# A change to a kernel

A Trainium2 kernel in raw Bass. Each change is traced through the code before it is run; then its result is given, and at the end why.

## The inputs

From the reference program:

~~~python
D_MODEL = 1024
BATCH = 1
SEQ = 512
DEPTH = 2
DEC_BATCH = 1
DEC_SEQ = 32
PAST_LEN = 512
CHUNK = 64
Q_BLOCK = 128
HEAD_DIM = 64
FOX_HEADS = 8
DIFF_HEADS = 4
RWKV_HEADS = 8
FOX_W = FOX_HEADS * HEAD_DIM
DIFF_W = DIFF_HEADS * 2 * HEAD_DIM
RWKV_W = RWKV_HEADS * HEAD_DIM
BRANCH_W = 512
N_BRANCH = 3
DECAY_LORA = 64
AAA_LORA = 64
GATE_LORA = 128
RWKV_IN = 3 * RWKV_W + DECAY_LORA + AAA_LORA + GATE_LORA
ROT_DIM = HEAD_DIM // 4
ROPE_THETA = 500000.0
N_MEM = 256
XATTN_HEADS = 4
XATTN_HEAD_DIM = 128
XATTN_W = XATTN_HEADS * XATTN_HEAD_DIM
FFN_HIDDEN = -(-8 * D_MODEL // (3 * 256)) * 256
IN_SPLITS = (FOX_W, FOX_W, FOX_W, FOX_HEADS, DIFF_W, DIFF_W, DIFF_W, RWKV_IN, N_BRANCH * D_MODEL)
IN_WIDTH = sum(IN_SPLITS)
RWKV_SPLITS = (RWKV_W, RWKV_W, RWKV_W, DECAY_LORA, AAA_LORA, GATE_LORA)
FORGET_BIAS_MEAN = 2.0
RMS_EPS = 1e-6
RWKV_GN_EPS = 64e-5
kernel_name = 'hybrid_fox_diff_rwkv7_stream_step'
~~~

The reference program's inputs, by name, type and shape:

~~~text
x_prompt: float32 [1, 512, 1024]
x_sample: float32 [1, 32, 1024]
mem_prompt: float32 [1, 256, 1024]
cache_fox_k: float32 [2, 1, 512, 8, 64]
cache_fox_v: float32 [2, 1, 512, 8, 64]
cache_fox_logf: float32 [2, 1, 512, 8]
cache_diff_k: float32 [2, 1, 512, 4, 2, 64]
cache_diff_v: float32 [2, 1, 512, 4, 128]
state_rwkv: float32 [2, 1, 8, 64, 64]
state_rwkv_shift: float32 [2, 1, 1792]
cache_mem_k: float32 [2, 1, 256, 4, 128]
cache_mem_v: float32 [2, 1, 256, 4, 128]
norm_mix_pre: float32 [2, 1024]
norm_mix_post: float32 [2, 1024]
w_in: float32 [2, 1024, 7944]
fox_forget_bias: float32 [2, 8]
diff_lambda: float32 [2, 4, 64]
diff_subln: float32 [2, 128]
rwkv_mu: float32 [2, 1792]
rwkv_w0: float32 [2, 512]
rwkv_w2: float32 [2, 64, 512]
rwkv_a0: float32 [2, 512]
rwkv_a2: float32 [2, 64, 512]
rwkv_g2: float32 [2, 128, 512]
rwkv_kk_scale: float32 [2, 512]
rwkv_ka: float32 [2, 512]
rwkv_rk: float32 [2, 8, 64]
rwkv_ln_gain: float32 [2, 512]
rwkv_ln_bias: float32 [2, 512]
w_branch: float32 [2, 3, 512, 1024]
w_out: float32 [2, 1024, 1024]
norm_x_pre: float32 [2, 1024]
norm_x_post: float32 [2, 1024]
norm_mem: float32 [2, 1024]
w_xq: float32 [2, 1024, 512]
w_xkv: float32 [2, 1024, 1024]
w_xo: float32 [2, 512, 1024]
norm_ffn_pre: float32 [2, 1024]
norm_ffn_post: float32 [2, 1024]
w_ffn_in: float32 [2, 1024, 5632]
w_ffn_out: float32 [2, 2816, 1024]
~~~

## The kernel

This version passes the check below. Parts that the changes do not touch are left out, as marked.

~~~python
from contextlib import ExitStack
import math
import numpy as np
import concourse.bass as bass
from concourse import mybir
F32 = mybir.dt.float32
BF16 = mybir.dt.bfloat16
F32R = mybir.dt.float32r
ACT = mybir.ActivationFunctionType
ALU = mybir.AluOpType
AX = mybir.AxisListType
ds = bass.ds
D_MODEL, SEQ, DEPTH, DEC_SEQ, PAST = 1024, 512, 2, 32, 512
CHUNK, HEAD_DIM, FOX_HEADS, DIFF_HEADS, RWKV_HEADS = 64, 64, 8, 4, 8
# ... lines 15 to 19 left out
P = 128
T = SEQ + DEC_SEQ
HT = T // 2
# ... lines 23 to 35 left out
FORGET_AT = 2
# ... lines 37 to 58 left out
R_FQ, R_FK, R_FV, R_DQ, R_DK, R_DV = (i * 512 for i in range(6))
# ... lines 60 to 72 left out
for _name, _w in (("norm_mix_pre", 8), ("norm_mix_post", 8), ("norm_x_pre", 8), ("norm_x_post", 8), ("norm_mem", 8),
                  ("norm_ffn_pre", 8), ("norm_ffn_post", 8), ("rwkv_mu", 14), ("rwkv_w0", 4), ("rwkv_a0", 4),
                  ("rwkv_kk_scale", 4), ("rwkv_ka", 4), ("rwkv_rk", 4), ("rwkv_ln_gain", 4), ("rwkv_ln_bias", 4),
                  ("diff_subln", 1), ("state_rwkv_shift", 14)):
# ... lines 77 to 85 stand in the diff
GROUP = 32
DIFF_TILES = (4, 0, 1, 2, 3)
RW_LOADS = 10
def constants():
# ... lines 90 to 93 left out
    put("ident", np.eye(P))
# ... lines 95 to 106 left out
    same = r // 16 == s // 16
# ... lines 108 to 123 left out
def build_program(nc, A, C_const, C_rope, O):
    (y_prompt, y_sample, p_fox_k, p_fox_v, p_fox_logf, p_diff_k, p_diff_v, p_state, p_shift, p_mem_k, p_mem_v,
# ... lines 126 to 132 stand in the diff
        def twins(name, shape):
# ... lines 134 to 139 stand in the diff
        hT, hTR = twins("hT", [P, KM, T])
        ring = sb("ring", [P, RING, 8, P])
        WHI = sb("WHI", [P, 2, 8, P], F32R)
        WLO = sb("WLO", [P, 2, 8, P], F32R)
        brT, brTR = twins("brT", [P, 12, T])
        CB = sb("CB", [P, NCONST])
        identb = sb("identb", [P, P], BF16)
        mfoxb = sb("mfoxb", [P, P], BF16)
# ... lines 148 to 152 left out
        lam4 = sb("lam4", [P, 4, HEAD_DIM])
        lamp = sb("lamp", [P, 2, HEAD_DIM])
        VR = sb("VR", [P, P])
        PLF = sb("PLF", [P, 4, 8])
# ... lines 157 to 163 stand in the diff
        def vec(name, i):
            return VT[:, _v[name] + i:_v[name] + i + 1]
        def bank_on(b):
            return PS[:, b:min(b + 2, 8), :].rearrange("p a n -> p (a n)")
# ... lines 168 to 175 left out
        def carver(start=0):
            at = [start]
            def carve(*dims, of=U):
# ... lines 179 to 185 stand in the diff
                return v.rearrange(f"p ({names}) -> p {names}", **{"abc"[i]: d for i, d in enumerate(dims)})
            return carve
        cv = carver(0)
        SQ, RS = cv(KM, T), cv(T)
        xtok = cv(5, D_MODEL)
        FOX_BUF = 2 * T + 2 * (T + PAST) + 2 * T + 2 * (4 + 9 + 5) * HEAD_DIM
        cv = carver(FOX_BUF)
        EST = cv(4, T)
        AF = cv(T)
# ... lines 195 to 214 stand in the diff
        ESTL = carver(NU - KM * T - 4 * HT)(4, HT)
        XHI, XLO = brTR[:, 0:KM, :], carver(max(PAST_IN, 2 * FOX_BUF))(KM, T, of=UR)
        RSI = carver(max(PAST_IN, 2 * FOX_BUF) + KM * T)(T)
        FG = carver(max(PAST_IN, 2 * FOX_BUF) + KM * T + T)(T)
        cv = carver(0)
        ROPE = cv(2, T)
        DTMP, DST = cv(T), cv(3, 8)
# ... lines 222 to 231 left out
        cv = carver(FOX_BUF + 2 * T + PAST + T + (4 + 9 + 5) * P)
# ... lines 233 to 239 left out
        LO = carver(3 * TP + 5 * TP + 9 * 4 * CHUNK + 36 * CHUNK * 2 + 18 * CHUNK)(12, T)
        cv = carver(0)
# ... lines 242 to 244 left out
        BE, KH = cv(9, CHUNK), cv(9, CHUNK)
# ... lines 246 to 260 left out
        cv = carver(KM * T + T)
        YT, YL = cv(KM, T), carver(KM * T + T)(KM, T, of=UR)
# ... lines 263 to 270 left out
        cv = carver(KM * T + T)
        MKV = cv(2, 2 * 512)
        CKT, CVT = cv(2, 512), cv(2, 512)
# ... lines 274 to 280 left out
        cv = carver(0)
        GH, GL = cv(KF, T, of=UR), cv(KF, T, of=UR)
        cv = carver(2 * KF * T)
# ... lines 284 to 289 left out
        cv = carver(KM * T + T)
# ... lines 291 to 302 left out
        est_stored, est_free = [sem(f"est_stored{i}") for i in range(4)], sem("est_free")
# ... lines 304 to 307 left out
        lf_step, lf_turned, lf_put, lf_stored, dc_ready = (
            sem(n) for n in ("lf_step", "lf_turned", "lf_put", "lf_stored", "dc_ready"))
        plf_loaded = sem("plf_loaded")
        fx_loaded = [[sem(f"fx_loaded{b}{h}") for h in range(2)] for b in range(2)]
        fx_stored = [sem("fx_stored0"), sem("fx_stored1")]
        fx_scaled, fx_scores, fx_max, fx_exp, fx_norm, fx_turned, fx_put, fx_out, fx_evac = (
# ... lines 314 to 327 left out
        rw_mm, rw_ev, rw_eva = ([sem(f"rw_{n}{g}") for g in range(3)] for n in ("mm", "ev", "eva"))
# ... lines 329 to 333 left out
        fx_rows, shift_stored, lo_w_loaded = (
            sem(n) for n in ("fx_rows", "shift_stored", "lo_w_loaded"))
# ... lines 336 to 353 left out
        def _(sp):
# ... lines 355 to 362 left out
            for l in range(DEPTH):
                n = [0]
                def unit(name, row, kn, col, use, width=P, branch=None):
                    pos = n[0] % RING
                    n[0] += 1
                    sp.wait_ge(*last_use[pos])
                    last_use[pos] = use
                    if branch is not None:
                        src = A[name][ds(l, 1), branch:branch + 1].rearrange("l i (k p) n -> p (l i k) n", p=P)
                    else:
                        src = A[name][ds(l, 1)].rearrange("l (k p) n -> p (l k) n", p=P)
                    sp.dma_start(ring[:, pos, 0:kn, 0:width],
                                 src[:, row:row + kn, col:col + width]).then_inc(slot_loaded[pos], 16)
                load = sp.dma_start
                def after_phase(k):
                    sp.wait_ge(bar, (l * NBAR + k + 1) * 4)
                def branch_loads():
                    def fox_loads(it):
                        g = l * 4 + it
# ... lines 382 to 402 stand in the diff
                        rows = lambda r: proj_d[ds(it * 256 + (r + P * h), P), :]
                        n = 8 + 2 * it + h
                        for i in range(2):
                            sp.wait_ge(late_stored[2 * n % 4 + i], 16 * (l * (N_LATE // 2) + n // 2 + 1))
                        sp.wait_ge(df_free[h], g + 1)
                        load(DQ[h], rows(R_DQ)).then_inc(s, 16)
                        load(DK[h][:, 0:T], rows(R_DK)).then_inc(s, 16)
                        load(DVR[h], rows(R_DV)).then_inc(s, 16)
                        load(DPK[h], A["cache_diff_k"][ds(l, 1), :, :, ds(it * 2 + h, 1), :, :]
# ... lines 412 to 417 left out
                    for it in range(FOX_HEADS // 2):
                        if it < 3:
                            fox_loads(it + 1)
                        else:
                            for h in range(2):
                                sp.wait_ge(fx_free[h], l * 4 + 5)
# ... lines 424 to 533 left out
        def _(pe):
# ... lines 535 to 649 left out
            for l in range(DEPTH):
# ... lines 651 to 674 left out
                for v in range(FORGET_AT + 1, N_IN):
# ... lines 676 to 685 left out
                    if v == FORGET_AT + 3:
# ... lines 687 to 689 left out
                        tr(PS[0:DEC_SEQ, 7, 32:40], AF[0:8, SEQ:T], ident[0:8, 0:8]).then_inc(lf_turned, 1)
                def late(s):
                    n, h, k0 = s // 4, s % 4 // 2, s % 2 * 4
                    v = V_LATE + n
                    if k0 == 0:
                        if h == 0:
                            pe.wait_ge(split_done, l * SPLITS + v + 2)
                        pe.wait_ge(late_evac, l * 2 * N_LATE + 2 * n + h + 1)
                    for k in range(k0, k0 + 4):
                        xhi, xlo = of_h_split(k)
                        whi, wlo = (w[:, v % 2, k, :] for w in (WHI, WLO))
                        for i, (w, x) in enumerate(((whi, xhi), (whi, xlo), (wlo, xhi))):
                            ins = mm(PS[:, 7, 0:HT], w, half(x, h), start=(k == 0 and i == 0), stop=(k == 7 and i == 2))
                    if k0 == 4:
                        ins.then_inc(late_done, 1)
                pe.wait_ge(lf_put, l + 1)
                late(0)
                pe.wait_ge(tile_freed_act, l * TILES + G_IN + N_IN + 4)
                pe.wait_ge(tile_freed_dve, l * TILES + G_IN + N_IN + 4)
                for it in range(FOX_HEADS // 2):
# ... lines 710 to 803 stand in the diff
                        s0 = 4 * 12 + 14 * (2 * it + h)
                        if (it, h) == (0, 0):
                            late(s0)
                        pe.wait_ge(df_loaded[h], (g + 1) * 16 * 5)
                        for i, src in enumerate((DQ[h], DK[h])):
# ... lines 809 to 819 left out
                            if i == 0 and (it, h) == (0, 0):
                                late(s0 + 1)
                                pe.wait_ge(fx_evac, l * 8 + 10)
# ... lines 823 to 945 left out
                for it in range(RWKV_HEADS // 4):
                    for p in range(2):
# ... lines 948 to 977 left out
                        def stage(s, gr):
# ... lines 979 to 989 left out
                            B, K, A, AR = (lambda c: BE[:, ch(c), :], lambda c: KH[:, ch(c), :],
# ... lines 991 to 1210 left out
        def _(act):
            def f(out, in_, func, **kw):
                return act.activation(out, in_, func, **kw)
            def copy(out, in_):
                return act.copy(out, in_)
# ... lines 1216 to 1264 left out
            for l in range(DEPTH):
# ... lines 1266 to 1278 left out
                for v, j in enumerate(IN_ORDER):
# ... lines 1280 to 1291 left out
                    else:
                        act.wait_ge(est_free, l * 12 + e + 1)
# ... lines 1294 to 1300 left out
                    if v == FORGET_AT + 4:
                        act.wait_ge(lf_turned, 2 * l + 2)
                        copy(LFT[:, 0:4, :].rearrange("p a b -> p (a b)"), PS[:, 7, 0:32])
                        copy(LFT[0:DEC_SEQ, 4, :], PS[0:DEC_SEQ, 7, 32:40])
                        act.drain().then_inc(lf_put, 1)
                def late_put(q):
                    act.wait_ge(late_free, l * 2 * N_LATE + q + 1)
                    act.wait_ge(late_done, l * 2 * N_LATE + q + 1)
                    copy(ESTL[:, q % 4, :], PS[:, 7, 0:HT]).then_inc(late_evac, 1)
                for it in range(FOX_HEADS // 2):
# ... lines 1311 to 1333 stand in the diff
                        i = FOX_TILES[k][1]
                        b = next_job()
# ... lines 1336 to 1353 stand in the diff
                        act.wait_ge(df_turned, g * 18 + 9 * h + 1)
                        copy(DVT[h][:, 0:4, :].rearrange("p a b -> p (a b)"), PS[:, 4, :]).then_inc(df_put, 1)
                        act.wait_ge(df_turned, g * 18 + 9 * h + 2)
                        copy(DK[h][:, T:T + PAST], PS[:, 5, :]).then_inc(df_put, 1)
                        q0 = 24 + 7 * (2 * it + h)
                        late_put(q0)
# ... lines 1360 to 1366 left out
                        for k in range(7):
                            if k < 5:
                                i = DIFF_TILES[k]
                                m, n = (P, (i + 1) * P) if i < 4 else (DEC_SEQ, T)
                                for c in range(2):
                                    act.wait_ge(df_max, g * 20 + 10 * h + 2 * k + c + 1)
                                    f(DPB[0:m, k % 3, c, 0:n], diff_scores(k, c)[0:m, 0:n], ACT.Exp,
                                      bias=DST[0:m, k % 3, c:c + 1], accum_out=DST[0:m, k % 3, 2 + c:3 + c])
# ... lines 1375 to 1420 left out
                for p in range(4):
                    for i in range(3):
                        j = 3 * p + i
                        act.wait_ge(lo_done, l * 12 + j + 1)
                        for s in range(2):
                            src, to = PS[:, 2 * (j % 3) + s, 0:HT], half(LO[:, 4 * i + p, :], s)
# ... lines 1427 to 1608 left out
        def _(dve):
# ... lines 1610 to 1723 left out
            ident = const("ident")
# ... lines 1725 to 1732 left out
            for l in range(DEPTH):
# ... lines 1734 to 1752 left out
                for v, j in enumerate(IN_ORDER):
# ... lines 1754 to 1764 left out
                    dve.wait_ge(est_free, l * 12 + e + 1)
# ... lines 1766 to 1775 left out
                    e += 1
# ... lines 1777 to 1784 stand in the diff
                        dve.wait_ge(plf_loaded, (l + 1) * 48)
                        tt(lamp[:, :, :], lam4[:, 0:4:2, :], lam4[:, 1:4:2, :], ALU.mult)
                        dve.drain()
                        dve.tensor_reduce(small[:, 12:14], lamp[:, :, :], AX.X, ALU.add)
# ... lines 1789 to 1791 left out
                        tt(small[:, 16:17], small[:, 15:16], small[:, 14:15], ALU.subtract)
# ... lines 1793 to 1800 left out
                    if v == FORGET_AT + 2:
                        dve.wait_ge(lf_turned, 2 * l + 1)
                        copy(LFX[0:8, T:T + PAST], PS[0:8, 6, :])
                        copy(LFX[0:8, 0:T], AF[0:8, :])
                        dve.drain()
                        dve.tensor_tensor_scan(DC[0:8, 0:SEQ], ones_row[:, 0:SEQ], LFX[0:8, 0:SEQ], 0.0, ALU.mult, ALU.add)
                    if v == FORGET_AT + 3:
                        dve.tensor_tensor_scan(DC[0:8, T:T + PAST], ones_row[:, 0:PAST], LFX[0:8, T:T + PAST], 0.0,
                                               ALU.mult, ALU.add)
                        dve.drain()
# ... lines 1811 to 1817 stand in the diff
                    split_unit(l, V_LATE + n + 2)
# ... lines 1819 to 1864 stand in the diff
                    for h in range(2):
                        for i, x in enumerate((DQ[h], DK[h])):
# ... lines 1867 to 2287 left out
        def _(pool):
            dma = pool.dma_start
            def wait(sem_, value):
                pool.wait_ge(sem_, value)
# ... lines 2292 to 2295 left out
            for l in range(DEPTH):
                for name, row in _v.items():
                    a = A[name][ds(l, 1)]
                    n = NVEC_OF[name]
                    if name == "rwkv_rk":
                        src = a.rearrange("l (r h) d -> (l r) (h d)", r=4)
                    elif name == "state_rwkv_shift":
                        src = a.rearrange("l b (r c) -> (l b r) c", c=P)
                    else:
                        src = a.rearrange("l (r c) -> (l r) c", c=P)
# ... lines 2306 to 2313 left out
                wait(vec_loaded, (l + 1) * 16 * 17)
                wait(plf_loaded, (l + 1) * 48)
                phase_end(pool, l, 0)
                def est_kept(e):
                    wait(est_stored[e % 4], 16 * (l * 3 + e // 4 + 1))
                    pool.sem_inc(est_free, 1)
                e = 0
                for v, j in enumerate(IN_ORDER):
                    if j is None:
                        continue
                    wait(tile_freed_act, l * TILES + G_IN + v + 5)
                    wait(tile_freed_dve, l * TILES + G_IN + v + 5)
                    dma(proj_d[j * P:(j + 1) * P, :], EST[:, e % 4, :]).then_inc(est_stored[e % 4], 16)
# ... lines 2327 to 2336 stand in the diff
                        dma(s_fox_logf[ds(l, 1)].rearrange("l b t h -> (l b t) h"), LFT[0:DEC_SEQ, 4, :]) \
                            .then_inc(lf_stored, 16)
                for e in (10, 11):
                    est_kept(e)
                def late_kept(q):
                    wait(late_stored[q % 4], 16 * (l * (N_LATE // 2) + q // 4 + 1))
                    pool.sem_inc(late_free, 1)
                def late_store(q):
                    wait(late_evac, l * 2 * N_LATE + q + 2)
                    r, h = (12 + LATE_ORDER[q // 2]) * P, q % 2
                    dma(proj_d[r:r + P, h * HT:(h + 1) * HT], ESTL[:, q % 4, :]).then_inc(late_stored[q % 4], 16)
                    if q >= 2:
# ... lines 2349 to 2366 stand in the diff
                    for h in range(2):
                        q0 = 24 + 7 * (2 * it + h)
                        late_store(q0)
                        wait(df_put, g * 18 + 9 * h + 4)
                        dma(p_diff_v[ds(l, 1), :, :, ds(it * 2 + h, 1), :]
                            .rearrange("l b (t p) h d -> p (l b t h) d", p=P), DVT[h][:, 0:4, :]) \
                            .then_inc(df_stored[h], 16)
                        dma(s_diff_v[ds(l, 1), :, :, ds(it * 2 + h, 1), :].rearrange("l b t h d -> (l b t h) d"),
                            DVT[h][0:DEC_SEQ, 4, :]).then_inc(df_stored[h], 16)
# ... lines 2376 to 2383 left out
                        wait(df_evac, g * 2 + h + 2)
                        wait(df_stored[h], (g + 1) * 64)
# ... lines 2386 to 2446 left out
            for b in range(5):
                pool.wait_ge(end_put, b + 1)
                to = y_prompt[0, b * P:(b + 1) * P, 0:512] if b < 4 else y_sample[0, :, 0:512]
# ... lines 2450 to 2463 left out
def kernel(**inputs):
# ... lines 2465 to 2475 left out
    for name, a in zip(("const", "rope"), constants()):
        arrays[f"in_{name}_dram"] = a
        tables.append(nc.dram_tensor(f"in_{name}_dram", a.shape, _mybir.dt.from_np(a.dtype), kind="ExternalInput").ap())
    outs = [nc.dram_tensor(f"out_{i}_dram", shape, _mybir.dt.float32, kind="ExternalOutput").ap()
            for i, shape in enumerate(_OUTS)]
# ... lines 2481 to 2483 left out
~~~

## The check

Each version is built for the chip and then run in the instruction-level simulator with its race detector on. The run must end, and the outputs must be finite and agree with the reference within bounds. A version can fail by a data race, a semaphore race, a deadlock, NaN or inf, wrong values, a read of memory that it has not written, or a refusal by the build. The simulator fills memory that was never written with NaN and refuses most reads of bytes that still belong to an earlier tile.

## Change 1, to the kernel above

~~~diff
--- before.py
+++ after.py
@@ -77,9 +77,14 @@
     _v[_name], NVEC_OF[_name] = _n, _w
     _n += _w
 NVEC = _n
-FOX_TILES = ((0, 0), (1, 0), (0, 4), (0, 1), (1, 1), (1, 4), (0, 2), (1, 2), (0, 3), (1, 3))
-FOX_SLOT = (0, 1, 4, 2, 3, 5, 0, 1, 2, 3)
-FOX_VALUES = {4: (0, 1), 7: (3, 4), 8: (2, 5), 10: (6, 7), 12: (8, 9)}
+FOX_TILES = ((0, 0), (1, 0), (None, 4), (0, 1), (1, 1), (0, 2), (1, 2), (0, 3), (1, 3))
+N_FT = len(FOX_TILES)
+FOX_BANK = (0, 1, 2, 0, 1, 2, 3, 0, 1)
+FOX_SLOT = (0, 1, 4, 2, 3, 0, 1, 2, 3)
+FOX_FIRST = 4
+FOX_JOBS = FOX_FIRST + N_FT
+PIECES = 3
+PIECES_IN = 9
 X_TILES = ((None, 4),) + tuple((h, i) for h in range(4) for i in range(4))
 N_XT = len(X_TILES)
 N_XTURN = 8 + N_XT
@@ -126,7 +131,7 @@
      s_fox_k, s_fox_v, s_fox_logf, s_diff_k, s_diff_v, s_state, s_shift) = O
     proj_d = nc.dram_tensor("proj_scratch", (R_END, T), F32).ap()
     gate_d = nc.dram_tensor("gate_scratch", (3 * D_MODEL, T), F32).ap()
-    dcum_d = nc.dram_tensor("dcum_scratch", (2, FOX_HEADS, T + PAST), F32).ap()
+    dcum_d = nc.dram_tensor("dcum_scratch", (PIECES, FOX_HEADS, T + PAST), BF16).ap()
     with ExitStack() as ctx:
         def sb(name, shape, dt=F32):
             return ctx.enter_context(nc.sbuf_tensor(name, shape, dt))
@@ -134,6 +139,8 @@
             at = -(-nc.sbuf_base // 32) * 32
             t = sb(name, shape)
             return t, nc.alloc_sbuf_tensor_at(name + "_r", shape, F32R, offset=at)
+        def short_twin(name, at, n):
+            return nc.alloc_sbuf_tensor_at(name + "_s", [P, n], BF16, offset=at)
         def sem(name):
             return ctx.enter_context(nc.semaphore(name))
         xT = sb("xT", [P, KM, T])
@@ -157,7 +164,9 @@
         WF = sb("WF", [P, KM, GROUP])
         GSEL = sb("GSEL", [P, 8])
         NU = 26000
+        U_AT = -(-nc.sbuf_base // 32) * 32
         U, UR = twins("U", [P, NU])
+        US = short_twin("U", U_AT, 2 * NU)
         PS = ctx.enter_context(nc.psum_tensor("PS", [P, 8, 512], F32))
         def const(name):
             return CB[:, _c[name][0]:_c[name][1]]
@@ -179,7 +188,7 @@
                 n = int(np.prod(dims))
                 v = of[:, at[0]:at[0] + n]
                 at[0] += n
-                assert at[0] <= NU, at[0]
+                assert at[0] <= (2 * NU if of is US else NU), at[0]
                 if len(dims) == 1:
                     return v
                 names = " ".join("abc"[:len(dims)])
@@ -195,20 +204,26 @@
         DC = cv(T + PAST)
         LFT = cv(5, 8)
         LFX = cv(T + PAST)
-        NDC = cv(T + PAST)
+        PIECES_AT = FOX_BUF + 5 * T + T + PAST + 40 + T + PAST
+        DCP = carver(2 * PIECES_AT)(PIECES, T + PAST, of=US)
+        cv(T + PAST)
         TZ = cv(2, T)
         ONES = cv(SEQ)
         PAST_IN = FOX_BUF + 5 * T + 3 * (T + PAST) + 40 + 2 * T + SEQ
         HH = carver(NU - KM * T)(KM, T, of=UR)
         cv = carver(0)
-        FQ, FK, FVR, FPK, FVT, FKT = ([], [], [], [], [], [])
-        for _ in range(2):
-            FQ.append(cv(2, T))
-            FK.append(cv(2, T + PAST))
-            FVR.append(cv(2, T))
-            FPK.append(cv(2, 4, HEAD_DIM))
-            FVT.append(cv(2, 9, HEAD_DIM))
-            FKT.append(cv(2, 5, HEAD_DIM))
+        FQ, FK, FVR, FPK, FVT, FKT, FDQ, FDK = ([], [], [], [], [], [], [], [])
+        for b in range(2):
+            cv = carver(b * FOX_BUF)
+            FQ.append(cv(T))
+            FK.append(cv(T + PAST))
+            FVR.append(cv(T))
+            FPK.append(cv(4, P))
+            FVT.append(cv(9, P))
+            FKT.append(cv(5, P))
+            cv = carver(2 * (b * FOX_BUF + 3 * T + PAST + (4 + 9 + 5) * P))
+            FDQ.append(cv(T, of=US))
+            FDK.append(cv(T + PAST, of=US))
         cv = carver(max(PAST_IN, 2 * FOX_BUF))
         FP, FPT = cv(3, T), cv(6, 5 * P)
         FST = cv(3, 4)
@@ -382,21 +397,24 @@
                         for r in range(3):
                             e = 3 * it + r
                             sp.wait_ge(est_stored[e % 4], 16 * (l * 3 + e // 4 + 1))
-                        sp.wait_ge(lf_stored, (l + 1) * 64)
+                        sp.wait_ge(lf_stored, (l + 1) * 48)
                         sp.wait_ge(fx_rows, l * 2 + min(it, 1) + 1)
+                        b = it % 2
+                        early, late_s = fx_loaded[b]
+                        rows = lambda r: proj_d[it * P + r:it * P + r + P, :]
+                        hd = lambda name: A[name][ds(l, 1), :, :, it * 2:it * 2 + 2, :] \
+                            .rearrange("l b (t p) h d -> p (l b t) (h d)", p=P)
                         for h in range(2):
-                            b, s = it % 2, fx_loaded[it % 2][h]
-                            rows = lambda r: proj_d[it * P + r + 64 * h:it * P + r + 64 * h + 64, :]
-                            hd = lambda name: A[name][ds(l, 1), :, :, it * 2 + h, :] \
-                                .rearrange("l b (t p) d -> p (l b t) d", p=P)
                             sp.wait_ge(fx_free[h], g + 1)
-                            load(FVR[b][0:64, h, :], rows(R_FV)).then_inc(s, 16)
-                            load(FK[b][0:64, h, 0:T], rows(R_FK)).then_inc(s, 16)
-                            load(FPK[b][:, h, :, :], hd("cache_fox_k")).then_inc(s, 16)
-                            load(FQ[b][0:64, h, :], rows(R_FQ)).then_inc(s, 16)
-                            load(FQ[b][64:65, h, :], dcum_d[0, it * 2 + h:it * 2 + h + 1, 0:T]).then_inc(s, 16)
-                            load(FK[b][65:66, h, :], dcum_d[1, it * 2 + h:it * 2 + h + 1, :]).then_inc(s, 16)
-                            load(FVT[b][:, h, 5:9, :], hd("cache_fox_v")).then_inc(s, 16)
+                        load(FVR[b], rows(R_FV)).then_inc(early, 16)
+                        load(FK[b][:, 0:T], rows(R_FK)).then_inc(early, 16)
+                        load(FQ[b], rows(R_FQ)).then_inc(late_s, 16)
+                        for h in range(2):
+                            r = 64 * h
+                            load(FDQ[b][r:r + PIECES, :], dcum_d[:, it * 2 + h, 0:T]).then_inc(late_s, 16)
+                            load(FDK[b][r + PIECES:r + 2 * PIECES, :], dcum_d[:, it * 2 + h, :]).then_inc(late_s, 16)
+                        load(FPK[b], hd("cache_fox_k")).then_inc(early, 16)
+                        load(FVT[b][:, 5:9, :], hd("cache_fox_v")).then_inc(early, 16)
                     def diff_loads(it, h):
                         g = l * 2 + it
                         s = df_loaded[h]
@@ -710,94 +728,125 @@
                     g = l * 4 + it
                     job = [0]
                     def put_bank():
-                        j = job[0]
+                        j = g * FOX_JOBS + job[0]
                         job[0] += 1
-                        pe.wait_ge(fx_put, g * 16 + j + 1)
+                        pe.wait_ge(fx_put, j + 1)
                         return PS[:, 4 + j % 2, :]
-                    def fox_prologue(h):
-                        pe.wait_ge(fx_loaded[it % 2][h], (l * 2 + it // 2 + 1) * 16 * 7)
+                    rows_of = [slice(64 * h, 64 * h + 64) for h in range(2)]
+                    pieces_of = [slice(64 * h, 64 * h + 2 * PIECES) for h in range(2)]
+                    q_all, k_all, d_q, d_k = FQ[it % 2], FK[it % 2], FDQ[it % 2], FDK[it % 2]
+                    def turned(src, n):
+                        b = put_bank()
+                        for t in range(n):
+                            ins = tr(b[:, t * P:(t + 1) * P], src(t), ident)
+                        ins.then_inc(fx_turned, 1)
+                    def fox_new_rows():
+                        pe.wait_ge(fx_loaded[it % 2][0], (l * 2 + it // 2 + 1) * 16 * 4)
+                        turned(lambda t: FVR[it % 2][:, t * P:(t + 1) * P], 4)
+                        turned(lambda t: k_all[:, t * P:(t + 1) * P], 4)
+                    def fox_past_rows():
+                        turned(lambda t: FPK[it % 2][:, t, :], 4)
+                        b = put_bank()
+                        tr(b[0:DEC_SEQ, 0:P], FVR[it % 2][:, SEQ:T], ident)
+                        tr(b[0:DEC_SEQ, P:2 * P], k_all[:, SEQ:T], ident).then_inc(fx_turned, 1)
+                    def fox_scores(k):
+                        i = FOX_TILES[k][1]
+                        n, q = (i + 1) * P, slice(i * P, (i + 1) * P)
+                        banks = [(FOX_BANK[k + h], rows_of[h], pieces_of[h]) for h in range(2)]
+                        for b, r, d in banks:
+                            mm(PS[:, b, 0:n], q_all[r, q], k_all[r, 0:n], start=True, stop=False)
+                        for b, r, d in banks:
+                            mm(PS[:, b, 0:n], d_q[d, q], d_k[d, 0:n], start=False, stop=False)
+                        for b, r, d in banks:
+                            mm(PS[:, b, n - P:n], identb[:, :], mfoxb[:, :], start=False, stop=True).then_inc(fx_scores, 1)
+                    def fox_sample_scores():
+                        pe.wait_ge(fx_put, g * FOX_JOBS + 2 + 1 + 2)
+                        pe.wait_ge(fx_evac, g * 2 + 2)
+                        outs = [(slice(32 * h, 32 * h + 32), rows_of[h], pieces_of[h]) for h in range(2)]
+                        for o, r, d in outs:
+                            mm(PS[o, 2, :], q_all[r, SEQ:T], k_all[r, T:T + PAST], start=True, stop=False)
+                        for o, r, d in outs:
+                            mm(PS[o, 3, 0:32], q_all[r, SEQ:T], k_all[r, SEQ:T], start=True, stop=False)
+                        for o, r, d in outs:
+                            mm(PS[o, 2, :], d_q[d, SEQ:T], d_k[d, T:T + PAST], start=False, stop=True)
+                        for o, r, d in outs:
+                            mm(PS[o, 3, 0:32], d_q[d, SEQ:T], d_k[d, SEQ:T], start=False, stop=False)
+                        for o, r, d in outs:
+                            ins = mm(PS[o, 3, 0:32], identb[0:32, 0:32], mfoxb[0:32, 0:32], start=False, stop=True)
+                        ins.then_inc(fx_scores, 1)
+                    def fox_turn(k):
+                        i = FOX_TILES[k][1]
+                        pe.wait_ge(fx_norm, g * N_FT + k + 1)
+                        if i < 4:
+                            turned(lambda t: FP[:, k % 3, t * P:(t + 1) * P], i + 1)
+                            return
                         b = put_bank()
                         for t in range(5):
                             w = P if t < 4 else DEC_SEQ
-                            ins = tr(b[0:w, t * 64:(t + 1) * 64], FVR[it % 2][0:64, h, t * P:t * P + w], ident[0:64, 0:64])
+                            ins = tr(b[0:w, t * 64:(t + 1) * 64], FP[0:64, k % 3, t * P:t * P + w], ident[0:64, 0:64])
                         ins.then_inc(fx_turned, 1)
-                        b = put_bank()
+                    def fox_values(k):
+                        i = FOX_TILES[k][1]
+                        pe.wait_ge(fx_put, g * FOX_JOBS + FOX_FIRST + k + 1 + 1 + 2)
+                        if i == 0:
+                            pe.wait_ge(fx_evac, g * 2 + 2)
+                        for t in range(i + 1):
+                            for h, r in enumerate(rows_of):
+                                ins = mm(PS[r, 6, i * P:(i + 1) * P], FVT[it % 2][:, t, r],
+                                         FPT[:, FOX_SLOT[k + h], t * P:(t + 1) * P], start=(t == 0), stop=(t == i))
+                        if i == 3:
+                            ins.then_inc(fx_out, 1)
+                    def fox_sample_values():
+                        pe.wait_ge(fx_put, g * FOX_JOBS + FOX_FIRST + 2 + 1 + 2)
+                        pe.wait_ge(fx_exp, g * N_FT + 7)
+                        pt = FPT[:, FOX_SLOT[2], :]
                         for t in range(5):
-                            w = P if t < 4 else DEC_SEQ
-                            ins = tr(b[0:w, t * 64:(t + 1) * 64], FK[it % 2][0:64, h, t * P:t * P + w], ident[0:64, 0:64])
-                        ins.then_inc(fx_turned, 1)
-                        b = put_bank()
-                        for t in range(4):
-                            ins = tr(b[0:64, t * P:(t + 1) * P], FPK[it % 2][:, h, t, :], ident)
-                        ins.then_inc(fx_turned, 1)
-                    def fox_scores(k):
-                        h, i = FOX_TILES[k]
-                        if i == 0:
-                            pe.wait_ge(fx_scaled, g * 2 + h + 1)
-                        if k >= 3:
-                            pe.wait_ge(fx_exp, g * 10 + k - 2)
-                        b = k % 3
-                        if i < 4:
-                            n = (i + 1) * P
-                            q = FQ[it % 2][0:66, h, i * P:(i + 1) * P]
-                            mm(PS[:, b, 0:n], q, FK[it % 2][0:66, h, 0:n], start=True, stop=False)
-                            ins = mm(PS[:, b, n - P:n], identb[:, :], mfoxb[:, :], start=False, stop=True)
-                        else:
-                            pe.wait_ge(fx_put, g * 16 + (3, 6)[h] + 2)
-                            pe.wait_ge(fx_evac, g * 2 + 2)
-                            q = FQ[it % 2][0:66, h, SEQ:T]
-                            mm(PS[0:32, b, :], q, FK[it % 2][0:66, h, T:T + PAST], start=True, stop=True)
-                            mm(PS[0:32, b + 1, 0:32], q, FK[it % 2][0:66, h, SEQ:T], start=True, stop=False)
-                            ins = mm(PS[0:32, b + 1, 0:32], identb[0:32, 0:32], mfoxb[0:32, 0:32], start=False,
-                                     stop=True)
-                        ins.then_inc(fx_scores, 1)
-                    def fox_turn(k):
-                        h, i = FOX_TILES[k]
-                        pe.wait_ge(fx_norm, g * 10 + k + 1)
-                        b = put_bank()
-                        if i < 4:
-                            for t in range(i + 1):
-                                ins = tr(b[:, t * P:(t + 1) * P], FP[:, k % 3, t * P:(t + 1) * P], ident)
-                        else:
-                            for t in range(5):
-                                w = P if t < 4 else DEC_SEQ
-                                ins = tr(b[0:w, t * 32:(t + 1) * 32], FP[0:32, k % 3, t * P:t * P + w],
-                                         ident[0:32, 0:32])
-                        ins.then_inc(fx_turned, 1)
-                    def fox_values(tiles):
-                        pe.wait_ge(fx_put, g * 16 + 6 + tiles[1] + 1 + 2)
-                        if tiles == (0, 1):
-                            pe.wait_ge(fx_evac, g * 2 + 2)
-                        i = FOX_TILES[tiles[0]][1]
-                        heads = [(h, slice(64 * h, 64 * h + 64), FPT[:, FOX_SLOT[k], :]) for h, k in enumerate(tiles)]
-                        if i < 4:
-                            for t in range(i + 1):
-                                for h, o, pt in heads:
-                                    ins = mm(PS[o, 6, i * P:(i + 1) * P], FVT[it % 2][:, h, t, :], pt[:, t * P:(t + 1) * P],
-                                             start=(t == 0), stop=(t == i))
-                        else:
-                            for t in range(4):
-                                for h, o, pt in heads:
-                                    mm(PS[o, 3, 64:96], FVT[it % 2][:, h, 5 + t, :], pt[:, t * 32:(t + 1) * 32],
-                                       start=(t == 0), stop=False)
-                            for h, o, pt in heads:
-                                ins = mm(PS[o, 3, 64:96], FVT[it % 2][0:32, h, 4, :], pt[0:32, 128:160], start=False,
-                                         stop=True)
-                        if tiles == (8, 9):
-                            ins.then_inc(fx_out, 1)
-                    for k in range(13):
-                        if k < 2:
-                            fox_prologue(k)
-                        if k < 10:
-                            fox_scores(k)
-                        if k in (10, 11):
-                            fox_turn(k - 2)
-                        if k < (12 if it else 11):
-                            late(12 * it + k + (0 if it else 1))
-                        if 2 <= k <= 9:
-                            fox_turn(k - 2)
-                        if k in FOX_VALUES:
-                            fox_values(FOX_VALUES[k])
+                            w, v = (P, 5 + t) if t < 4 else (DEC_SEQ, 4)
+                            for h, r in enumerate(rows_of):
+                                mm(PS[r, 3, 480:512], FVT[it % 2][0:w, v, r], pt[0:w, t * 64 + 32 * h:t * 64 + 32 * h + 32],
+                                   start=(t == 0), stop=(t == 4))
+                    def slice_of(m):
+                        late(12 * it + m - 1)
+                    fox_new_rows()
+                    pe.wait_ge(fx_scaled, g + 1)
+                    if it:
+                        pe.wait_ge(fx_exp, g * N_FT)
+                    fox_scores(0)
+                    if it:
+                        slice_of(1)
+                    fox_past_rows()
+                    slice_of(2)
+                    fox_sample_scores()
+                    fox_turn(0)
+                    slice_of(3)
+                    fox_turn(1)
+                    slice_of(4)
+                    pe.wait_ge(fx_exp, g * N_FT + 2)
+                    fox_scores(3)
+                    fox_values(0)
+                    fox_turn(2)
+                    slice_of(5)
+                    pe.wait_ge(fx_exp, g * N_FT + 3)
+                    fox_scores(5)
+                    slice_of(6)
+                    fox_turn(3)
+                    fox_turn(4)
+                    pe.wait_ge(fx_exp, g * N_FT + 5)
+                    fox_scores(7)
+                    slice_of(7)
+                    fox_turn(5)
+                    fox_values(3)
+                    slice_of(8)
+                    fox_turn(6)
+                    fox_sample_values()
+                    slice_of(9)
+                    fox_turn(7)
+                    slice_of(10)
+                    fox_turn(8)
+                    fox_values(5)
+                    slice_of(11)
+                    fox_values(7)
+                    slice_of(12)
                 for it in range(DIFF_HEADS // 2):
                     g = l * 2 + it
                     for h in range(2):
@@ -1311,23 +1360,25 @@
                     g = l * 4 + it
                     job = [0]
                     def next_job():
-                        j = job[0]
+                        j = g * FOX_JOBS + job[0]
                         job[0] += 1
-                        act.wait_ge(fx_turned, g * 16 + j + 1)
+                        act.wait_ge(fx_turned, j + 1)
                         return PS[:, 4 + j % 2, :]
-                    def fox_prologue(h):
-                        for to in (FVT, FKT):
-                            b = next_job()
-                            copy(to[it % 2][:, h, 0:4, :].rearrange("p a b -> p (a b)"), b[:, 0:256])
-                            copy(to[it % 2][0:DEC_SEQ, h, 4, :], b[0:DEC_SEQ, 256:320])
-                            act.drain().then_inc(fx_put, 1)
+                    def fox_new_put(to):
                         b = next_job()
-                        copy(FK[it % 2][0:64, h, T:T + PAST], b[0:64, :]).then_inc(fx_put, 1)
+                        copy(to[it % 2][:, 0:4, :].rearrange("p a b -> p (a b)"), b).then_inc(fx_put, 1)
+                    def fox_past_put():
+                        b = next_job()
+                        copy(FK[it % 2][:, T:T + PAST], b).then_inc(fx_put, 1)
+                        b = next_job()
+                        copy(FVT[it % 2][0:DEC_SEQ, 4, :], b[0:DEC_SEQ, 0:P])
+                        copy(FKT[it % 2][0:DEC_SEQ, 4, :], b[0:DEC_SEQ, P:2 * P])
+                        act.drain().then_inc(fx_put, 1)
                     def fox_exp(k):
                         i = FOX_TILES[k][1]
-                        act.wait_ge(fx_max, g * 10 + k + 1)
-                        m, n = (P, (i + 1) * P) if i < 4 else (DEC_SEQ, T)
-                        f(FP[0:m, k % 3, 0:n], bank_on(k % 3)[0:m, 0:n], ACT.Exp, bias=FST[0:m, k % 3, 0:1],
+                        act.wait_ge(fx_max, g * N_FT + k + 1)
+                        m, n = (P, (i + 1) * P) if i < 4 else (2 * DEC_SEQ, T)
+                        f(FP[0:m, k % 3, 0:n], bank_on(FOX_BANK[k])[0:m, 0:n], ACT.Exp, bias=FST[0:m, k % 3, 0:1],
                           accum_out=FST[0:m, k % 3, 1:2])
                         act.drain().then_inc(fx_exp, 1)
                     def fox_put(k):
@@ -1336,18 +1387,36 @@
                         if i < 4:
                             copy(FPT[:, FOX_SLOT[k], 0:(i + 1) * P], b[:, 0:(i + 1) * P]).then_inc(fx_put, 1)
                         else:
-                            copy(FPT[:, FOX_SLOT[k], 0:P], b[:, 0:P])
-                            copy(FPT[0:32, FOX_SLOT[k], P:P + 32], b[0:32, P:P + 32])
+                            copy(FPT[:, FOX_SLOT[k], 0:256], b[:, 0:256])
+                            copy(FPT[0:DEC_SEQ, FOX_SLOT[k], 256:320], b[0:DEC_SEQ, 256:320])
                             act.drain().then_inc(fx_put, 1)
-                    for k in range(12):
-                        if k < 2:
-                            fox_prologue(k)
-                        if k < 10:
-                            fox_exp(k)
-                        if k % 2 == (1 if it else 0):
-                            late_put(6 * it + k // 2)
-                        if k >= 2:
-                            fox_put(k - 2)
+                    fox_new_put(FVT)
+                    fox_new_put(FKT)
+                    fox_exp(0)
+                    fox_exp(1)
+                    fox_past_put()
+                    late_put(6 * it)
+                    fox_put(0)
+                    fox_exp(2)
+                    fox_put(1)
+                    late_put(6 * it + 1)
+                    fox_exp(3)
+                    fox_exp(4)
+                    fox_put(2)
+                    fox_exp(5)
+                    late_put(6 * it + 2)
+                    fox_put(3)
+                    fox_put(4)
+                    fox_exp(6)
+                    fox_exp(7)
+                    fox_put(5)
+                    fox_exp(8)
+                    late_put(6 * it + 3)
+                    fox_put(6)
+                    fox_put(7)
+                    late_put(6 * it + 4)
+                    fox_put(8)
+                    late_put(6 * it + 5)
                 for it in range(DIFF_HEADS // 2):
                     g = l * 2 + it
                     for h in range(2):
@@ -1777,8 +1846,8 @@
                     if v == 1:
                         split_unit(l, 4)
                     if v == 3:
-                        dve.memset(FQ[0][64:66, :, :], 1.0)
-                        dve.memset(FK[0][64:66, :, :], 1.0)
+                        dve.memset(FDQ[0], -1.0)
+                        dve.memset(FDK[0], 1.0)
                         dve.memset(ONES, 1.0)
                         dve.drain().then_inc(fx_rows, 1)
                     if v == 8:
@@ -1811,7 +1880,17 @@
                         dve.tensor_tensor_scan(DC[0:8, SEQ:T], ones_row[:, 0:DEC_SEQ], LFX[0:8, SEQ:T],
                                                DC[0:8, T + PAST - 1:T + PAST], ALU.mult, ALU.add)
                         dve.drain()
-                        ts(NDC[0:8, :], DC[0:8, :], -1.0, None, ALU.mult)
+                    if v == PIECES_IN:
+                        rest = LFX[0:8, :]
+                        copy(DCP[0:8, 0, :], DC[0:8, :])
+                        dve.drain()
+                        tt(rest, DC[0:8, :], DCP[0:8, 0, :], ALU.subtract)
+                        dve.drain()
+                        copy(DCP[0:8, 1, :], rest)
+                        dve.drain()
+                        tt(rest, rest, DCP[0:8, 1, :], ALU.subtract)
+                        dve.drain()
+                        copy(DCP[0:8, 2, :], rest)
                         dve.drain().then_inc(dc_ready, 1)
                 def late_split(n):
                     dve.wait_ge(late_done, l * 2 * N_LATE + 2 * n + 2)
@@ -1819,46 +1898,59 @@
                 for it in range(FOX_HEADS // 2):
                     g = l * 4 + it
                     def fox_max(k):
-                        h, i = FOX_TILES[k]
-                        m, n = (P, (i + 1) * P) if i < 4 else (DEC_SEQ, T)
-                        dve.wait_ge(fx_scores, g * 10 + k + 1)
-                        dve.tensor_reduce(FST[0:m, k % 3, 0:1], bank_on(k % 3)[0:m, 0:n], AX.X, ALU.max,
+                        i = FOX_TILES[k][1]
+                        m, n = (P, (i + 1) * P) if i < 4 else (2 * DEC_SEQ, T)
+                        dve.wait_ge(fx_scores, g * N_FT + k + 1)
+                        dve.tensor_reduce(FST[0:m, k % 3, 0:1], bank_on(FOX_BANK[k])[0:m, 0:n], AX.X, ALU.max,
                                           negate=True).then_inc(fx_max, 1)
                     def fox_norm(k):
-                        h, i = FOX_TILES[k]
-                        m, n = (P, (i + 1) * P) if i < 4 else (DEC_SEQ, T)
-                        dve.wait_ge(fx_exp, g * 10 + k + 1)
+                        i = FOX_TILES[k][1]
+                        m, n = (P, (i + 1) * P) if i < 4 else (2 * DEC_SEQ, T)
+                        dve.wait_ge(fx_exp, g * N_FT + k + 1)
                         dve.reciprocal(FST[0:m, k % 3, 2:3], FST[0:m, k % 3, 1:2])
                         dve.drain()
                         ts(FP[0:m, k % 3, 0:n], FP[0:m, k % 3, 0:n], FST[0:m, k % 3, 2:3], None, ALU.mult) \
                             .then_inc(fx_norm, 1)
-                    def fox_scale(h):
-                        dve.wait_ge(fx_loaded[it % 2][h], (l * 2 + it // 2 + 1) * 16 * 7)
-                        ts(FQ[it % 2][0:64, h, :], FQ[it % 2][0:64, h, :], HEAD_DIM ** -0.5, None, ALU.mult).then_inc(fx_scaled, 1)
+                    def fox_scale(it):
+                        dve.wait_ge(fx_loaded[it % 2][1], (l * 2 + it // 2 + 1) * 16 * 5)
+                        ts(FQ[it % 2], FQ[it % 2], HEAD_DIM ** -0.5, None, ALU.mult).then_inc(fx_scaled, 1)
                     def fox_evac():
                         dve.wait_ge(fx_out, g + 1)
                         copy(brT[:, it, 0:SEQ], PS[:, 6, :])
-                        copy(brT[:, it, SEQ:T], PS[:, 3, 64:96])
+                        copy(brT[:, it, SEQ:T], PS[:, 3, 480:512])
                         dve.drain().then_inc(fx_evac, 2)
-                    for k in range(11):
-                        if k < 2:
-                            fox_scale(k)
-                        if k < 10:
-                            fox_max(k)
-                        if k >= 1:
-                            fox_norm(k - 1)
-                        if k in (3, 8):
-                            late_split(3 * it + k // 8)
-                        if (it, k) == (0, 2):
-                            dve.wait_ge(est_free, l * 12 + 16)
-                            dve.wait_ge(lf_stored, (l + 1) * 64)
-                            dve.memset(FQ[1][64:66, :, :], 1.0)
-                        if it == 0 and k in (4, 5):
-                            dve.memset(FK[1][64:66, k - 4, :], 1.0)
-                        if (it, k) == (0, 5):
-                            dve.drain().then_inc(fx_rows, 1)
+                    if it == 0:
+                        fox_scale(0)
+                    fox_max(0)
+                    fox_max(1)
+                    fox_norm(0)
+                    fox_norm(1)
+                    fox_max(2)
+                    fox_norm(2)
+                    if it == 0:
+                        dve.wait_ge(est_free, l * 12 + 16)
+                        dve.wait_ge(lf_stored, (l + 1) * 48)
+                        dve.memset(FDQ[1], -1.0)
+                        dve.memset(FDK[1], 1.0)
+                        dve.drain().then_inc(fx_rows, 1)
+                    fox_max(3)
+                    fox_max(4)
+                    fox_norm(3)
+                    fox_norm(4)
+                    late_split(3 * it)
+                    fox_max(5)
+                    fox_max(6)
+                    fox_norm(5)
+                    fox_max(7)
+                    fox_norm(6)
+                    fox_max(8)
+                    fox_norm(7)
+                    fox_norm(8)
+                    late_split(3 * it + 1)
+                    if it < 3:
+                        fox_scale(it + 1)
+                    fox_evac()
                     late_split(3 * it + 2)
-                    fox_evac()
                 dve.wait_ge(rope_loaded, 16 * (l + 1))
                 for it in range(DIFF_HEADS // 2):
                     g = l * 2 + it
@@ -2327,10 +2419,9 @@
                     if e >= 2:
                         est_kept(e - 2)
                     e += 1
-                    if v == FORGET_AT + 5:
+                    if v == PIECES_IN + 1:
                         wait(dc_ready, l + 1)
-                        dma(dcum_d[0], DC[0:8, :]).then_inc(lf_stored, 16)
-                        dma(dcum_d[1], NDC[0:8, :]).then_inc(lf_stored, 16)
+                        dma(dcum_d.rearrange("i h t -> h i t"), DCP[0:8, :, :]).then_inc(lf_stored, 16)
                         wait(lf_put, l + 1)
                         dma(p_fox_logf[ds(l, 1)].rearrange("l b (t p) h -> p (l b t) h", p=P), LFT[:, 0:4, :]) \
                             .then_inc(lf_stored, 16)
@@ -2349,18 +2440,17 @@
                         late_kept(q - 2)
                 for it in range(FOX_HEADS // 2):
                     g = l * 4 + it
-                    for h in range(2):
-                        wait(fx_put, g * 16 + (3, 6)[h] + 2)
-                        for t, op, os_ in ((FVT, p_fox_v, s_fox_v), (FKT, p_fox_k, s_fox_k)):
-                            dma(op[ds(l, 1), :, :, it * 2 + h, :].rearrange("l b (t p) d -> p (l b t) d", p=P),
-                                t[it % 2][:, h, 0:4, :]).then_inc(fx_stored[h], 16)
-                            dma(os_[ds(l, 1), :, :, it * 2 + h, :].rearrange("l b t d -> (l b t) d"),
-                                t[it % 2][0:DEC_SEQ, h, 4, :]).then_inc(fx_stored[h], 16)
-                        for q in ((0, 1), (2, 3, 4, 5))[h]:
-                            late_store(6 * it + q)
+                    wait(fx_put, g * FOX_JOBS + FOX_FIRST + 2)
+                    for i, (t, op, os_) in enumerate(((FVT, p_fox_v, s_fox_v), (FKT, p_fox_k, s_fox_k))):
+                        dma(op[ds(l, 1), :, :, it * 2:it * 2 + 2, :].rearrange("l b (t p) h d -> p (l b t) (h d)", p=P),
+                            t[it % 2][:, 0:4, :]).then_inc(fx_stored[i], 16)
+                        dma(os_[ds(l, 1), :, :, it * 2:it * 2 + 2, :].rearrange("l b t h d -> (l b t) (h d)"),
+                            t[it % 2][0:DEC_SEQ, 4, :]).then_inc(fx_stored[i], 16)
+                    for q in range(6):
+                        late_store(6 * it + q)
                     for h in range(2):
                         wait(fx_evac, g * 2 + h + 3)
-                        wait(fx_stored[h], (g + 1) * 64)
+                        wait(fx_stored[h], (g + 1) * 32)
                         pool.sem_inc(fx_free[h], 1)
                 for it in range(DIFF_HEADS // 2):
                     g = l * 2 + it
~~~

### Trace

1. The diff, hunk by hunk.
- Tables: tiles go from 10 to 9, with one sample tile (k=2) for both heads; FOX_BANK, FOX_SLOT and FOX_JOBS=13 are set.
- dcum_d becomes bf16 (3,8,1056).
- short_twin and US give a bf16 alias of U; the carver bound is widened.
- DCP replaces NDC. FQ, FK, FVR, FPK, FVT and FKT hold both heads on 128 partitions, and FDQ and FDK are new.
- SP: loads are split over `early` and `late_s`; lf_stored drops from 64 to 48.
- PE: the fox loop is rewritten over banks 0-6 with late slices interleaved.
- ACT: the order of exps, puts and late_puts is rewritten.
- DVE: new memsets, three-piece split at v=9, new fox order.
- Pool: one dcum store at v=10, and fx_stored waits of 32.

2. Space. T=544, T+PAST=1056. One buffer is 544+1056+544+18*128 = 4448 words. FDQ (272) and FDK (528) end at 5248, below FOX_BUF = 6592. The US offset `2 * (b * FOX_BUF + 3 * T + PAST + (4 + 9 + 5) * P)` is 2*4448 for b=0, exactly at the end of FKT. U_AT uses the same rounding as twins, so the alias starts with U.

3. Does DCP overlap something? EST is 6592-8768, AF to 9312, DC to 10368, LFT to 10408, LFX to 11464. PIECES_AT = 6592+2720+1056+40+1056 = 11464, and DCP needs 1584 words, to 13048. Only 1056 are reserved, so piece 2 lies on TZ[0] (12520 onward). The printed lines show no TZ user. Piece 2 is written at v=9, after the scans of v=4 and 5; the users of TZ are left out, so this stays a small risk.

4. Buffer 1 over the input data. FDQ[1]/FDK[1] are 11040-11840, over LFX and DCP. The memset follows `dve.wait_ge(lf_stored, (l + 1) * 48)`: dcum, p_logf and s_logf are three DMAs of 16. FQ[1] over EST is covered by est_free l*12+16 before fx_rows. FVT[1] and FKT[1] over LFT are covered by the same 48.

5. Memset of FDQ[0] and FDK[0] at v=3 falls on RS (4352-4896) and the start of xtok. Both belong to the norm and load before the projections, and DVE has by then evacuated projected tiles. The norm lines are left out; nothing printed reads RS at v=3.

6. Decay arithmetic. FDQ is -1, with rows r..r+2 loaded with pieces; FDK is 1, with rows r+3..r+5 loaded. Six rows give sum(q pieces) - sum(k pieces) = DC_q - DC_k. The pieces are bf16(x), bf16(rest), bf16(rest), with a drain between each pair, so close to 24 bits survive. FQ is scaled but FDQ is not, as required. All 128 rows are initialised before use.

7. Load counts. `early` gets FVR, FK, FPK, FVT = 4, against `16 * 4`. `late_s` gets FQ plus 2*2 = 5, against `16 * 5`. DVE waits on late_s and PE follows through fx_scaled g+1. Refills need fx_free, so no later load can fill either count. The DMA shapes include [3,544], [3,1056], [128,4,128] and [32,128] on each side.

8. Jobs. PE order: 0 FVR, 1 FK, 2 FPK, 3 new sample rows, then turn k = job 4+k, with k rising 0..8; ACT takes them in the same order. The passing waits imply fx_put starts at 2; `j + 1` then means job j-2 is put. Global j keeps parity across the odd count 13: job 12 is bank 4, job 13 bank 5. values(7) waits for 13g+15, which is every put. sample_scores wants 5, so job 2, the past keys, is in.

9. Banks. k=0,1 in 0,1; k=2 in 2 with 3[0:32]; k=3,4 in 0,1 after exp 2; k=5,6 in 2,3 after exp 3; k=7,8 in 0,1 after exp 5. sample_values writes bank 3 at 480:512 after `fx_exp, g * N_FT + 7`, so exp(6), which reads bank 3 columns 0:384, is over. DVE reads it after fx_out; the next writer, sample_scores, waits fx_evac 2g+2. Bank 6 has the same guard in values(0).

10. FP, FPT and FST reuse. exp3 follows put0, exp4 put1, exp5 put2, exp8 put5. put5 overwrites slot 0 after turn(5), issued after values(0); the PSUM page says matmuls complete in program order. put7 on slot 2 follows turn(7), after values(3). DVE max(5) follows norm(2), max(8) follows norm(5).

11. Can the new order deadlock? Late slices for it=0: late(0) stands before the loop, then m=2..12 gives 1..11; for it=1, m=1..12 gives 12..23. Slice 3 needs late_put(6it), which ACT issues after past_put, and slice 2 is already issued. values(0) needs put1, behind exp2, whose scores were issued before turn(0). Slice 5 needs late_put(6it+1) and the previous late_split(3it-1), which waited for the previous slice 12. Slice 9 needs late_split(3it), behind norm(4) and slice 4, and late_put(6it+3), behind exp8 and slice 8. Slice 11 needs late_put(6it+4), behind put7. All of these move.

12. fox_scale(it+1) runs before fox_evac(it). Its loads need fx_free of g+2, that is frees through g-1 if it starts at 2, and not evac(it). For it=1, fx_rows 2 was given earlier. Pool frees g-1 after late_store 6(it-1)+5, whose slice ended the previous pass. No cycle appears.

13. Accumulation bits. Each head opens its bank, or its own quadrant of banks 2 and 3, with start=True; pieces and mask follow with start=False. In sample_values the heads are on partitions 0-63 and 64-127, so their starts clear separate quadrants.

14. Row tiles. In sample_scores, PS[32:64, 3] gets the pieces from rows 64-69, then the mask from rows 0-31. The PSUM page warns that writes from different row tiles of one tiling mode into one bank and quadrant can collide. One other matmul stands between them. In bank 2 the two heads use different row tiles but different quadrants, which that page measured only for pairs of different engines. Nothing orders the two bank 3 writes beyond PE queue order. This would matter most on silicon; whether the detector counts it is not shown.

15. Sample layout. FP rows 0:64 are turned to b[0:w, t*64:+64]; values take t*64+32h. FVT index 5+t is the past and 4 the new rows, as in FP columns 0:512 and 512:544. `PS[:, 3, 480:512]` goes to brT.

16. Pool. fx_stored[i] gets two DMAs, 32 per g. The wait 13g+6 means four jobs are put. dc_ready rises at v=9 and Pool waits at v=10.

17. Diff regions after fox. The carver at 11040 lies on FDQ[1], but its users run after the last fox scores. Buffer 0 is reloaded after the it=2 free, later than its last FDQ[0] read.

18. Weighing. No count, slot or order fails in the printed lines. What remains is the row-tile pair of step 14 and the TZ overlap of step 3. The riskiest new access is the memset of FDQ[1] and FDK[1] over LFX and DCP, closed by the lf_stored wait of 48. The forecast is a pass.

Verdict before the run: it passes the check (chance of passing: 71 in 100).

### Result

The version failed with a data race.

~~~text
PsumBankConflict: PSUM bank conflict (core 0): PE WRITE(PS) and the earlier PE WRITE(PS) both use PSUM bank 3, partitions 32-63, and nothing orders them: the earlier instruction is PE instruction #714 and engine PE is only synchronized with PE instructions through #692. PSUM collision: two Tensor Engine matmuls from different row tiles (stationary operands at SBUF partitions 64 and 0, tiling mode 32x32) write the same PSUM bank quadrant (partitions 32-63 and 32-63) without ordering. The PE array runs different row tiles of one tiling mode concurrently; on trn2 this is NRT error 1004 (PSUM_COLLISION) at 4 or more fp32 columns per matmul and silently wrong sums at 1-2 columns.
Prior Instruction I-2050 :  PE Matmult out=[dt.float32@PS_set+132608:[[4096, 32], [1, 32]]] in=[dt.bfloat16@U_s_52_set+3337952:[[52000, 6], [1, 32]], dt.bfloat16@U_s_52_set+3337408:[[52000, 6], [1, 32]]] start_tensor_calc=False stop_tensor_calc=False tile_size=(32, 32) tile_position=(64, 32) 
Current Instruction I-2052 :  PE Matmult out=[dt.float32@PS_set+132608:[[4096, 32], [1, 32]]] in=[dt.bfloat16@mfoxb_set:[[128, 32], [1, 32]], dt.bfloat16@identb_set:[[128, 32], [1, 32]]] start_tensor_calc=False stop_tensor_calc=True tile_size=(32, 32) tile_position=(0, 32)  update:S[fx_scores]++1
~~~

## Trying a fix

Step 14 found this: PE #714, the head 1 mask, reads identb at partitions 0-31, while the earlier pieces matmul reads row 64; both write bank 3, partitions 32-63. Head 1's mask operands must start at partition 64. Other printed mask matmuls contract all 128 rows.

~~~diff
--- before.py
+++ after.py
@@ -773,5 +773,6 @@
                             mm(PS[o, 3, 0:32], d_q[d, SEQ:T], d_k[d, SEQ:T], start=False, stop=False)
                         for o, r, d in outs:
-                            ins = mm(PS[o, 3, 0:32], identb[0:32, 0:32], mfoxb[0:32, 0:32], start=False, stop=True)
+                            m = slice(r.start, r.start + 32)
+                            ins = mm(PS[o, 3, 0:32], identb[m, m], mfoxb[m, m], start=False, stop=True)
                         ins.then_inc(fx_scores, 1)
                     def fox_turn(k):
~~~

Head 1's mask now runs in row tile 64, as its pieces do, so queue order suffices in bank 3, partitions 32-63. Counts and space stay as they are. The block [64:96, 64:96] of mfoxb likely equals [0:32, 0:32], since the full tiles use it as a causal mask on their diagonal block. The main risk is a second fault hidden behind this early stop, such as a memset over left-out users of U or a wait in the late slices; steps 8 to 12 make that less likely. Chance of passing: 77 in 100.

The patched version passed the check.

The run confirms that head 1's mask on partitions 64-95 clears the conflict and keeps the outputs within bounds; it was not run on a chip. The patch cures the fault and gives up nothing. The cause's "PE #714, the head 1 mask" is false: the message gives that number to the earlier instruction, the pieces matmul. That the other printed mask matmuls contract all 128 rows is true of `fox_scores` only: head 0's sample mask contracts 32 rows, but from partition 0, where its pieces start too. That the two mask blocks are equal was a guess at left-out lines.

## Why change 1 failed

The rule is the PSUM page's of the Trainium skill: two row tiles of one tiling mode must not write one bank and quadrant unordered, and queue order does not separate them. A chip would be harmed: the page measured error 1004 at 4 or more fp32 columns, and these writes have 32. Before the change, the sample-score operands, `FQ[it % 2][0:66, h, SEQ:T]` and the mask's, all started at partition 0.

The trace in hindsight. Step 14 is where the forecast went wrong. It named the exact pair and quadrant, then closed on "whether the detector counts it is not shown". The page that it cites already states the hazard as measured between two TensorE writes. The step never worked out the mode or the column count, and it noted one intervening matmul, although that orders nothing.

Step 18 then wrote "No count, slot or order fails", against step 14's own "Nothing orders the two bank 3 writes beyond PE queue order". Step 10's reliance on matmuls completing in program order concerns the reuse of FPT and does not excuse row tiles.

Step 14's bank 2 doubt, two heads in different quadrants, stands unchanged in the patched version. So does step 3's overlap of piece 2 with TZ. The simulator accepted both; neither was run on a chip.

To carry over. When heads are moved to separate partition halves, list for every accumulating matmul the start partition and row count of its stationary operand, the small mask matmul included. Two different row tiles of one mode into one bank and quadrant, with nothing ordering them, are a fault despite queue order.
